# A change to a kernel

A Trainium2 kernel in Tile. Each change is traced through the code before it is run; then its result is given, and at the end why.

## The inputs

From the reference program:

~~~python
D_MODEL = 1024
BATCH = 1
SEQ = 2048
DEPTH = 1
HGRN_KDIM = 128
HGRN_VDIM = 128
HGRN_HEADS = D_MODEL // HGRN_KDIM
HGRN_WIDTH = HGRN_HEADS * HGRN_KDIM
GLA_CHUNK = 64
SG_CHUNK = 128
SG_GROUP_CH = 128
SG_GROUPS = D_MODEL // SG_GROUP_CH
SG_WIDTH = SG_GROUPS * SG_GROUP_CH
IN_SPLITS = (HGRN_WIDTH, HGRN_WIDTH, HGRN_WIDTH, HGRN_WIDTH, HGRN_WIDTH,
             SG_WIDTH, SG_WIDTH, SG_WIDTH, D_MODEL, D_MODEL)
IN_WIDTH = 5 * HGRN_WIDTH + 3 * SG_WIDTH + 2 * D_MODEL
RMS_EPS = 1e-6
LN_EPS = 1e-5
LB_FLOOR = 1e-20
kernel_name = "hgrn2_spatial_gating_hybrid_encoder"
_drawn_inputs = setup_inputs
def setup_inputs(seed: int = 0) -> dict:
    key = jax.random.key(seed)
    ks = jax.random.split(key, 16)
    f32 = jnp.float32
    x = jax.random.normal(ks[0], (BATCH, SEQ, D_MODEL), f32)
    norm_w = 1.0 + 0.05 * jax.random.normal(ks[1], (DEPTH, D_MODEL), f32)
    w_in = jax.random.normal(ks[2], (DEPTH, D_MODEL, IN_WIDTH), f32) * D_MODEL ** -0.5
    lower_bounds = 0.1 * jax.random.normal(ks[3], (DEPTH, 2, HGRN_WIDTH), f32)
    gnorm_w = 1.0 + 0.05 * jax.random.normal(ks[4], (DEPTH, HGRN_VDIM), f32)
    ln_w = 1.0 + 0.05 * jax.random.normal(ks[5], (DEPTH, SG_WIDTH), f32)
    ln_b = 0.02 * jax.random.normal(ks[6], (DEPTH, SG_WIDTH), f32)
    w_s = jax.random.normal(ks[7], (DEPTH, SG_GROUPS, SG_CHUNK, SG_CHUNK), f32) * SG_CHUNK ** -0.5
    b_s = 1.0 + 0.1 * jax.random.normal(ks[8], (DEPTH, SG_GROUPS, SG_CHUNK), f32)
    w_proj_a = jax.random.normal(ks[9], (DEPTH, HGRN_WIDTH, D_MODEL), f32) * HGRN_WIDTH ** -0.5
    w_proj_b = jax.random.normal(ks[10], (DEPTH, SG_WIDTH, D_MODEL), f32) * SG_WIDTH ** -0.5
    w_out = jax.random.normal(ks[11], (DEPTH, D_MODEL, D_MODEL), f32) * D_MODEL ** -0.5
    final_norm_w = 1.0 + 0.05 * jax.random.normal(ks[12], (D_MODEL,), f32)
    return {"x": x, "norm_w": norm_w, "w_in": w_in, "lower_bounds": lower_bounds,
            "gnorm_w": gnorm_w, "ln_w": ln_w, "ln_b": ln_b, "w_s": w_s, "b_s": b_s,
            "w_proj_a": w_proj_a, "w_proj_b": w_proj_b, "w_out": w_out,
            "final_norm_w": final_norm_w}
def setup_inputs(seed=0):
    import zlib
    import numpy as np
    out = dict(_drawn_inputs(seed))
    spreads = {}
    factors = {'gnorm_w': 3.749, 'ln_w': 5.637, 'ln_b': 26.586, 'b_s': 3.136}
    for name, (base, spread) in spreads.items():
        noise = np.random.default_rng([zlib.crc32(name.encode()), seed]).standard_normal(out[name].shape)
        drawn = base * np.exp(spread * noise) if base else spread * noise
        out[name] = __import__('jax').numpy.asarray(drawn.astype(out[name].dtype))
    for name, factor in factors.items():
        out[name] = (out[name] * factor).astype(out[name].dtype)
    return out
~~~

## The kernel

This version passes the check below. Parts that the changes do not touch are left out, as marked.

~~~python
import math
from contextlib import ExitStack
from functools import partial
import concourse.bass as bass
import concourse.tile as tile
from concourse import mybir
from concourse._compat import with_exitstack
from concourse.masks import make_identity, make_lower_triangular, make_upper_triangular
F32 = mybir.dt.float32
F16 = mybir.dt.float16
BF16 = mybir.dt.bfloat16
I32 = mybir.dt.int32
# ... lines 13 to 23 left out
NSEG = 4
SEG = 512
# ... lines 26 to 38 left out
class Trunk:
# ... lines 40 to 46 left out
    def consts(self):
        nc, tc, ctx = self.nc, self.tc, self.ctx
        c = self.c = ctx.enter_context(tc.tile_pool(name="consts", bufs=1))
        self.sm = ctx.enter_context(tc.tile_pool(name="small", bufs=4))
# ... lines 51 to 60 left out
    def scale_x(self):
# ... lines 62 to 64 left out
        with tc.tile_pool(name="ctmp", bufs=1) as ct:
# ... lines 66 to 73 left out
            pb = self.pg.tile([P, 1], F32, name="pb", tag="misc")
            nc.tensor.matmul(pb, self.ones[0:1, :], m1, start=True, stop=True)
            t = ct.tile([P, 1], F32, name="nwm")
            nc.vector.tensor_scalar(out=t, in0=pb, scalar1=1e-30, scalar2=2.0 ** -7, op0=ALU.max, op1=ALU.mult)
# ... lines 78 to 103 left out
    def pow2(self, s, inv, ss, room=0):
# ... lines 105 to 109 left out
        nc.vector.tensor_scalar(out=inv, in0=t, scalar1=2.0 ** (64 - 15 + room), scalar2=None,
                                op0=ALU.mult)
        nc.vector.reciprocal(out=s, in_=inv)
    def plan(self):
# ... lines 114 to 118 left out
        self.todo, self.made, self.hooks = todo, [], []
    def unit(self, w, c0, ahead=2):
        while self.todo and len(self.made) < 1 + ahead and not (self.made and len(self.todo[0]) > 2):
            self.made.append((self.todo[0], self.hook(15 * SEG, self.load(*self.todo.pop(0)))))
        what, got = self.made.pop(0)
        assert what[0] is w and what[1] == c0
        return got() if callable(got) else got
    def step(self, most=2):
        if self.made and callable(self.made[-1][1]):
            self.made[-1] = self.made[-1][0], self.made[-1][1]()
        if self.todo and len(self.made) < most:
            self.made.append((self.todo[0], self.load(*self.todo.pop(0))))
    def load(self, w, c0, width=1):
# ... lines 132 to 135 left out
    def halves(self, w, c0, width):
# ... lines 137 to 139 left out
        for i in range(width):
# ... lines 141 to 144 left out
            junk = wt[:, 1] if wt is not None else got[0][1][:, 0]
# ... lines 146 to 150 left out
            got.append((raw, wt, sb))
            yield
        pb = self.pg.tile([P, 1], F32, name="misc")
        for i, (_, _, sb) in enumerate(got):
            for h in range(2):
                nc.tensor.matmul(pb, self.ones16, sb[:, h:h + 1], start=not (i or h), stop=(i == width - 1 and h == 1))
        s = sm.tile([P, 1], F32, name="ws")
        inv = sm.tile([P, 1], F32, name="winv")
        self.pow2(s, inv, pb)
        us = sm.tile([P, 1], F32, name="wus", bufs=12)
        nc.vector.tensor_tensor(out=us, in0=inv, in1=self.isx, op=ALU.mult)
        out = []
        for raw, wt, _ in got:
            if wt is None:
                wt = self.wu.tile([P, 2, K, N], F16, name="wsplit")
            for h in range(2):
                ks = slice(h * K // 2, (h + 1) * K // 2)
                nc.scalar.activation(out=wt[:, 0, ks], in_=raw[:, ks], func=AF.Copy, scale=s)
# ... lines 169 to 172 left out
            out.append(wt)
# ... lines 174 to 186 left out
    def hook(self, cols, f):
        got = []
        def once():
            if not got:
                got.append(f())
            return got[0]
        self.hooks.append((cols, once))
# ... lines 194 to 212 left out
    def x_tile(self, b, j, nwb, xt):
# ... lines 214 to 219 left out
        for i in range(2):
# ... lines 221 to 226 left out
            nc.scalar.activation(out=dst[:, 0, ks, ts], in_=pt, func=AF.Copy, scale=self.sx)
# ... lines 228 to 239 left out
    def phase1(self):
        nc, tc = self.nc, self.tc
        with ExitStack() as es:
            E = es.enter_context
            R = dict(side="right")
# ... lines 245 to 249 left out
            self.gat = E(tc.tile_pool(name="g_at", bufs=5, **R))
# ... lines 251 to 253 left out
            with tc.tile_pool(name="xp", bufs=3) as self.xp:
                first = [self.x_load(0)]
                self.scale_x()
                with tc.high_priority(40):
                    wi = self.load(*self.todo[0])
                for i in range(2):
                    t = self.gat.tile([P, SEG], F32, name="nwb", tag="at")
                    nc.sync.dma_start(out=t, in_=self.nw[i * SEG:(i + 1) * SEG].partition_broadcast(P))
                    nwb.append(t)
                for b in range(NSEG):
                    for j in range(4):
                        self.x_tile(b, j, nwb, first.pop() if first else self.x_load(4 * b + j))
                        if j == 1 and b == 0:
                            with tc.high_priority(40):
                                self.made.append((self.todo.pop(0), wi()))
                                wi = self.unit(self.w_in, C_I, ahead=0)
                                vt[0] = self.v_seg(0, *wi, range(1))
                        elif j % 2:
# ... lines 272 to 278 left out
            for d in range(2):
# ... lines 280 to 282 left out
                self.wd1.append(w1)
                f1 = c1.tile([P, SEG], F32, name=f"df_{d}")
                nc.gpsimd.memset(f1, 0.0)
                self.df.append(f1)
                m = c1.tile([P, P], F32, name=f"mask_{d}")
                (make_upper_triangular if d == 0 else make_lower_triangular)(nc, m, 1.0, True)
                self.mask.append(m)
            state, last, of, late, outs = None, None, [None] * NSEG, None, None
# ... lines 291 to 295 left out
            def finish(seg, cols=6 * SEG):
                nonlocal last, outs
                h, hh, d, s, ops, v = seg
                if last:
                    last()
# ... lines 301 to 310 left out
                last = states = self.hook(cols, go)
# ... lines 312 to 345 left out
            for t in range(2):
                self.first.append(self.pin.tile([P, SEG], F32, name="pin"))
# ... lines 348 to 352 left out
    def v_seg(self, b, wt, us, js=range(2), v=None):
        v = self.gv.tile([P, 4, U], F32, name="vt") if v is None else v
        for j in js:
            ps = self.pin.tile([P, 2, U], F32, name="pin")
            self.proj_tm(ps, wt, 2 * b + j)
            self.nc.scalar.activation(out=v[:, 2 * j:2 * j + 2, :], in_=ps, func=AF.Copy, scale=us)
        return v
    def q_seg(self, h, hh, s, wt, us):
# ... lines 361 to 364 left out
        nc.scalar.activation(out=sg, in_=ps, func=AF.Sigmoid, scale=us)
# ... lines 366 to 371 left out
    def gla_operands(self, h, hh, d, s, wt, us, q):
# ... lines 373 to 379 left out
        nc.scalar.activation(out=fz[:, 1:SEG + 1], in_=ps, func=AF.Sigmoid, scale=us)
        kk = gt.tile([P, SEG], F32, name="kk")
        nc.scalar.activation(out=kk, in_=ps, func=AF.Sigmoid, scale=nus)
# ... lines 383 to 410 left out
        first, last = (0, 1) if d == 0 else (1, 0)
        kt = gt.tile([P, 2, 6, 64], F32, name="kt")
        kh, wh = (z.rearrange("p (m n b c) -> p m n b c", m=2, b=2, c=64) for z in (kk, w))
        for dst, b in ((kt[:, :, 0:2], first), (kt[:, :, 2 + last::2], last)):
            nc.vector.tensor_tensor(out=dst, in0=kh[:, :, :, b], in1=wh[:, :, :, b], op=ALU.mult)
        fe2 = fe.rearrange("p (n b) -> p n b", b=2)
        nc.vector.tensor_tensor(out=kt[:, :, 2 + first::2], in0=kt[:, :, 0:2],
                                in1=fe2[:, :, last:last + 1].rearrange("p (m n) b -> p m n b", m=2)
# ... lines 419 to 421 left out
        nc.vector.tensor_tensor(out=e8[:, :, last], in0=fe2[:, :, 0], in1=fe2[:, :, 1], op=ALU.mult)
# ... lines 423 to 428 left out
    def gla_scores(self, d, kt, ff, at):
        nc, gt = self.nc, self.gt
        first, last = (0, 1) if d == 0 else (1, 0)
# ... lines 432 to 435 left out
        lr = slice(64 * last, 64 * last + 64)
        q2 = ff.rearrange("p (n t) -> p n t", t=P)
        keys = lambda n, b: kt[:, n // 2].rearrange("p b c -> p (b c)")[:, P * b:P * (b + 1)]
        for what, n in ((1, 0), (2, 0), (1, 1), (2, 1), (1, 2), (2, 2), (1, 3), (0, 0), (2, 3), (0, 2)):
            if what == 0:
                nc.tensor.matmul(s1[:, n:n + 2], keys(n, 0), q2[:, n:n + 2, fr], start=True, stop=True)
            elif what == 1:
# ... lines 443 to 454 left out
        if d == 0:
            at = self.gat.tile([P, 4, P], F32, name="at")
        with self.tc.high_priority(URGENT):
            nc.scalar.activation(out=ks, in_=pk, func=AF.Copy)
        if d == 0:
            first_half(at[fr, :, fr])
            nc.vector.tensor_tensor(out=at[:, :, lr], in0=s2,
                                    in1=m[:, lr].unsqueeze(1).to_broadcast([P, 4, 64]), op=ALU.mult)
        else:
# ... lines 464 to 466 left out
            nc.scalar.activation(out=at[fr, :, lr], in_=s2[fr], func=AF.Copy)
            for z in (fr, lr):
                nc.vector.tensor_tensor(out=at[z, :, z], in0=at[z, :, z], in1=ad[z], op=ALU.add)
        return at, ks
    def gla_states(self, hh, d, ks, e8, v, st):
        nc = self.nc
        last = 1 - d
# ... lines 474 to 479 left out
        for n in order:
            sn = self.gs.tile([P, P], F32, name="st")
            with self.tc.high_priority(URGENT):
                if st is None:
                    nc.vector.tensor_copy(out=sn, in_=pu[:, n, :])
                else:
                    nc.vector.scalar_tensor_tensor(out=sn, in0=st, scalar=e8[:, n, last:last + 1],
                                                   in1=pu[:, n, :], op0=ALU.mult, op1=ALU.add)
            st = sn
            states.append(sn)
        return states
    def gla_outputs(self, hh, d, at, o_st, q0, v, states):
# ... lines 492 to 495 left out
        for n, st in zip(order, states):
            if d:
                nc.tensor.matmul(po[:, n, :], at[:, n, :], v[:, n, hs], start=True, stop=(st is None))
            if st is not None:
                nc.tensor.matmul(po[:, n, :], q0[:, n * P:(n + 1) * P], st, start=(d == 0), stop=True)
        begin = states[0] is None
# ... lines 502 to 542 left out
    def z_sums(self, raw, tmp, s3=True, part=(0, 1)):
        tt = lambda out, x, y, op: self.nc.vector.tensor_tensor(out=out, in0=x, in1=y, op=op)
        a11, a21, a12, a22 = (raw[:, i] for i in range(4))
        if 0 in part:
# ... lines 547 to 549 left out
        if 1 in part:
            tt(tmp[:, 1], a21, a11, ALU.subtract)
            tt(tmp[:, 2], a12, tmp[:, 1], ALU.subtract)
    def xa(self, p, part, i, k):
        if part in (S1, S2, S4):
            return self.xs[p][k // 2][:, i, (S1, S2, S4).index(part), k % 2]
        return self.xT[2 * p + (part in (A22, S3))][:, i, 2 * k + (part in (A12, A22))]
    class Make:
        def __init__(self, tr, src, rt, scale, kind):
            self.tr, self.nc, self.src, self.rt, self.kind = tr, tr.nc, src, rt, kind
            self.s, self.inv = scale or (None, None)
        def load(self):
# ... lines 562 to 564 left out
        def need(self):
            if self.tmp is None:
                self.tmp = self.rt.tile([P, 3, SEG], F32, name="tmp")
        def square(self):
            self.need()
            sm, tr = self.tr.sm, self.tr
            ss = sm.tile([P, 2], F32, name="wss2")
            junk = self.tmp.rearrange("p i n -> p (i n)").bitcast(F16)
            for h in range(2):
                self.nc.scalar.activation(out=junk[:, 1024 * h:1024 * h + 1024], in_=self.raw[:, h],
                                          func=AF.Square, accum_out=ss[:, h:h + 1])
            self.sb = sm.tile([P, 2], BF16, name="wsb2")
            self.nc.gpsimd.tensor_copy(out=self.sb, in_=ss)
        def scale(self):
            self.s, self.inv = self.tr.scale([self.sb[:, i:i + 1] for i in range(2)], ("ws7", "winv7"), 12)
        def sums(self, i):
            self.need()
            if self.kind == "z":
                return self.tr.z_sums(self.raw.rearrange("p h (i t) -> p (h i) t", i=2), self.tmp, part=(i,))
            b11, b12, b21, b22 = self.blocks
            t2, t3, t4 = (self.tmp[:, j] if len(b11.shape) == 2 else
                          self.tmp[:, j].rearrange("p (k n) -> p k n", n=P) for j in range(3))
            sub = lambda out, x, y: self.nc.vector.tensor_tensor(out=out, in0=x, in1=y, op=ALU.subtract)
            if i == 0:
                sub(t3, b22, b12)
                sub(b12, b12, b11)
            else:
                sub(t2, b22, b12)
                sub(t4, b21, t2)
# ... lines 594 to 599 left out
        def split(self, i, pool=None):
            if i == 0:
                self.t = pool[0].tile([P, 2, 7 * SEG], F16, name="seven", tag=pool[1])
            at = (slice(0, 1024), slice(1024, 2048), slice(2048, 2816), slice(2816, 3584))[i]
            src = (self.flat[:, at] if i < 2 else
                   self.tmp.rearrange("p i n -> p (i n)")[:, at.start - 2048:at.stop - 2048])
            self.tr.split([self.t[:, a, at] for a in range(2)], src, self.s)
    def split(self, out, src, s):
        nc = self.nc
        nc.scalar.activation(out=out[0], in_=src, func=AF.Copy, scale=s)
        nc.vector.scalar_tensor_tensor(out=out[1], in0=src, scalar=s, in1=out[0], op0=ALU.mult, op1=ALU.subtract)
    def scale(self, sums, names, bufs):
        nc, sm = self.nc, self.sm
        pb = self.px()[:, 0, 0:1] if self.pq else self.pg.tile([P, 1], F32, name="misc")
        for i, sb in enumerate(sums):
            nc.tensor.matmul(pb, self.ones16, sb, start=(i == 0), stop=(i == len(sums) - 1))
        s = sm.tile([P, 1], F32, name=names[0], bufs=min(bufs, 3))
        inv = sm.tile([P, 1], F32, name=names[1], bufs=bufs)
        self.pow2(s, inv, pb, room=1)
        return s, inv
    def px(self):
        return self.pq.tile([P, 4, P], F32, name="px", bufs=2)
    def make_w(self, w, c0, u, rt, scale=None):
        wide = scale is not None
# ... lines 624 to 631 left out
        return self.Make(self, src, rt, scale, "wide" if wide else "unit")
    @staticmethod
    def wblock(t, i, part, k):
        if part in (T2, T3, T4):
            return t[:, i, 2048:].rearrange("p (j k n) -> p j k n", j=3, k=4)[:, part - T2, k]
        return t[:, i, 0:2048].rearrange("p (h k c n) -> p h k c n", h=2, k=4, c=2)[:, part // 2, k, part % 2]
    def seven(self, side, mm, su, take, lone=False):
# ... lines 639 to 641 left out
        def copy(ps):
            t = self.zs.tile([P, SEG], F32, name="zs")
            self.nc.scalar.activation(out=t, in_=ps, func=AF.Copy, scale=su)
# ... lines 645 to 668 left out
    def mm12(self, ps, lhs, rhs, start):
        nc = self.nc
        for k in range(4):
            for n, (x, y) in enumerate(((0, 0), (0, 1), (1, 0))):
                nc.tensor.matmul(ps, lhs(x, k), rhs(y, k), start=start and not (k or n),
                                 stop=k == 3 and n == 2, skip_group_check=True)
    def side_by_side(self, gens, slots):
        for n in range(7):
            for g in gens:
                next(g)
            for f in slots.get(n, ()):
                f()
    def alone(self, g, slots, whole=False):
        for n in range(8 if whole else 7):
            if n != 2:
                next(g)
            elif self.tail:
                next(self.tail)
                self.tail = None
            for f in slots.get(n, ()):
                f()
        self.tail = None if whole else g
    def value(self, ps, su, more):
        if more is not None:
            self.nc.vector.scalar_tensor_tensor(out=more, in0=ps, scalar=su, in1=more, op0=ALU.mult, op1=ALU.add)
        return more
    def func(self, out, ps, su, more, func):
        if more is None:
            self.nc.scalar.activation(out=out, in_=ps, func=func, scale=su)
# ... lines 698 to 705 left out
    def values(self):
# ... lines 707 to 719 left out
        def norm(t, u, ps):
# ... lines 721 to 724 left out
            nc.scalar.activation(out=v, in_=ps, func=AF.Gelu_apprx_tanh, scale=vus[u] if st.get("late") else wv[u][1])
# ... lines 726 to 752 left out
        right = dict(side="right", reuse_waits="tile")
# ... lines 754 to 758 left out
        self.own = [self.make_w(*x) for x in self.x_units()]
        first, second = self.own[0:2]
        for t in range(early, NT):
# ... lines 762 to 767 left out
            if t == 11:
                first.load()
            elif t == 12:
                first.square()
            elif t == 13:
                first.scale()
                first.sums(0)
                first.sums(1)
            elif t == 14:
                for i in range(4):
                    first.split(i, self.w7)
        second.load()
        second.square()
        second.scale()
        second.sums(0)
        second.sums(1)
# ... lines 784 to 793 left out
    def unit7(self, r):
        m = self.own[r]
        us = self.sm.tile([P, 1], F32, name="us7", bufs=6)
        self.nc.gpsimd.tensor_tensor(out=us, in0=m.inv, in1=self.isx, op=ALU.mult)
        return m.t, us
    def own_slots(self, r):
        a, b = self.own[r + 1], self.own[r + 2]
# ... lines 801 to 803 left out
        return {0: [lambda: half(0)], 1: [lambda: half(1), b.load], 3: [b.square], 4: [b.scale],
                5: [lambda: b.sums(0)], 6: [lambda: b.sums(1)]}
    def branch_b(self):
        nc, tc, sm = self.nc, self.tc, self.sm
        with ExitStack() as es:
# ... lines 809 to 816 left out
            def weigh(at):
                t = vl.tile([P, SEG], F32, name="vl")
                nc.sync.dma_start(out=t, in_=self.w_out[P * (at // 2):P * (at // 2 + 1),
                                                        SEG * (at % 2):SEG * (at % 2 + 1)])
                nc.scalar.activation(out=t, in_=t, func=AF.Square, accum_out=self.wss[:, at:at + 1])
            for u in range(4):
# ... lines 823 to 835 left out
                def values(p):
                    unit = self.unit7(2 * u)
                    def take(i, j, ps, more):
                        v = self.value(ps, unit[1], more)
                        t = self.zs.tile([P, SEG], F32, name="zs") if v is None else v
                        self.func(t, ps, unit[1], v, AF.Gelu_apprx_tanh)
                        yt = y[p, i, j].rearrange("p n t -> p (n t)")
                        nc.vector.tensor_tensor(out=yt, in0=yt, in1=t, op=ALU.mult)
                    return self.x_group(p, p, unit, take)
                def gates(p):
                    unit = self.unit7(2 * u + 1)
                    def take(i, j, ps, more):
                        yt = y[p, i, j].rearrange("p n t -> p (n t)")
                        sg = self.silu7(ps, unit[1], more)
                        nc.vector.tensor_tensor(out=yt, in0=yt, in1=sg, op=ALU.mult)
                        self.keep(0, p, u, i, j, yt, sg)
                    return self.x_group(p, p, unit, take)
                slots = self.own_slots(2 * u)
                todo = list(order)
                if u == 0:
                    slots.setdefault(0, []).append(lambda: self.mixing_bias(0, wsT, bsb))
                    slots.setdefault(6, []).append(lambda: self.mixing_bias(1, wsT, bsb))
                for n in (1, 1, 2, 2, 3, 3, 4, 5):
                    slots.setdefault(n, []).append(lambda: mix(*todo.pop(0)))
                self.side_by_side([values(p) for p in range(2)], slots)
                assert not todo
                slots = self.own_slots(2 * u + 1)
                for n in range(4):
                    slots.setdefault(n + 2, []).append(lambda at=4 * u + n: weigh(at))
                self.side_by_side([gates(p) for p in range(2)], slots)
    def silu7(self, ps, su, more):
        nc = self.nc
        v = self.value(ps, su, more)
        sg = self.zs.tile([P, SEG], F32, name="zs")
        self.func(sg, ps, su, v, AF.Sigmoid)
        if v is None:
            nc.vector.scalar_tensor_tensor(out=sg, in0=ps, scalar=su, in1=sg, op0=ALU.mult, op1=ALU.mult)
        else:
            nc.vector.tensor_tensor(out=sg, in0=v, in1=sg, op=ALU.mult)
        return sg
    def keep(self, kind, p, u, i, j, y, junk):
        nc = self.nc
        nc.sync.dma_start(out=self.y_d[kind][p][u][:, j, i], in_=y)
        at = 4 * u + 2 * j + i
        nc.scalar.activation(out=junk, in_=y, func=AF.Square, accum_out=self.yss[kind][p][:, at:at + 1])
    def z_scale(self, kind, p):
        nc, sm = self.nc, self.sm
        s1 = sm.tile([P, 1], F32, name="zss")
        nc.vector.tensor_reduce(out=s1, in_=self.yss[kind][p], op=ALU.add, axis=AX.X)
        sb = sm.tile([P, 1], BF16, name="zsb")
        nc.gpsimd.tensor_copy(out=sb, in_=s1)
        self.zscale[kind, p] = self.scale([sb], ("zs7", "zinv7"), 8)
    def make_z(self, kind, p, k, rt):
        src = lambda raw: self.nc.sync.dma_start(out=raw, in_=self.y_d[kind][p][k].rearrange("p h i t -> p h (i t)"))
        return self.Make(self, src, rt, self.zscale.get((kind, p)), "z")
    def merge_gates(self):
        nc, tc = self.nc, self.tc
        right = dict(side="right", reuse_waits="tile")
        self.w7b = self.ctx.enter_context(tc.tile_pool(name="w7b", bufs=1, **right)), "w7b"
        with ExitStack() as es:
            left = lambda name, bufs: es.enter_context(tc.tile_pool(name=name, bufs=bufs, reuse_waits="tile"))
            rt2, self.zs = left("rt2", 1), left("zs", 10)
            extra = [("wa", u) for u in range(4)] + [(("zb", p), k) for p in range(2) for k in range(4)] + \
                    [("wo", u) for u in range(4)]
            made = {}
            def out_scale():
                s1 = self.sm.tile([P, 1], F32, name="zss")
                nc.vector.tensor_reduce(out=s1, in_=self.wss, op=ALU.add, axis=AX.X)
                sb = self.sm.tile([P, 1], BF16, name="zsb")
                nc.gpsimd.tensor_copy(out=sb, in_=s1)
                self.out_scale = self.scale([sb], ("wos", "woinv"), 1)
            def begin(e):
                what, u = e
                if what == "wa":
                    m = self.make_w(self.w_proj_a, 0, u, rt2)
                elif what == "wo":
                    m = self.make_w(self.w_out, 0, u, rt2, self.out_scale)
                else:
                    if u == 0:
                        self.z_scale(0, what[1])
# ... lines 916 to 925 stand in the diff
            def end(e, i):
                m = made[e]
                for j in (2 * i, 2 * i + 1):
                    m.split(j, self.w7b)
                if i:
                    d = self.dram.tile([P, 2, 7 * SEG], F16, name=f"kept_{len(self.kept)}")
                    nc.sync.dma_start(out=d, in_=m.t)
                    self.kept[e] = d, m.inv
            begin(extra[0])
            for v in range(8):
                mat, u = v // 4, v % 4
                slots = self.own_slots(8 + v)
                add = lambda n, f: slots.setdefault(n, []).append(f)
                if v == 1:
# ... lines 940 to 945 stand in the diff
                        add((at + 1) % 7, partial(end, what, 0))
                        add((at + 1) % 7, partial(end, what, 1))
                        if e + 1 < len(extra):
                            add((at + 1) % 7, partial(begin, extra[e + 1]))
                def gate(p):
                    unit = self.unit7(8 + v)
                    def take(i, j, ps, more):
                        t = self.value(ps, unit[1], more)
                        g = self.zs.tile([P, SEG], F32, name="zs") if t is None else t
                        self.func(g, ps, unit[1], t, AF.Sigmoid)
                        nc.sync.dma_start(out=self.sg_d[mat][p][u][:, j, i], in_=g)
                    return self.x_group(p, p, unit, take)
                self.side_by_side([gate(p) for p in range(2)], slots)
        self.w7c = self.ctx.enter_context(tc.tile_pool(name="w7c", bufs=1, **right)), "w7c"
    def branch_a(self):
        nc = self.nc
        self.zs = self.ctx.enter_context(self.tc.tile_pool(name="zsz", bufs=10, reuse_waits="tile"))
        self.turns = []
        own, side, self.tail = self.own, 0, None
# ... lines 965 to 971 stand in the diff
            m = pb[i]
            slots = {3: [lambda: m.split(0, pools[i]), lambda: m.split(1)], 4: [lambda: m.split(2), lambda: m.split(3)]}
            if i:
                slots.update({0: [m.scale], 1: [lambda: m.sums(0), lambda: m.sums(1)]})
            if i < 3:
                slots[3].append(pb[i + 1].load)
                slots[6] = [pb[i + 1].square]
            return slots
        unit, z = {}, []
# ... lines 981 to 995 stand in the diff
        return z, lambda: make_pb(3)
    def late_turn(self, most=0):
        while len(self.turns) > most:
            self.turns.pop(0)()
    def ga_group(self, side, p, u, unit):
        nc = self.nc
        def turn(o, sg, i, j):
            pt = self.px()
            for n in range(4):
                nc.tensor.transpose(pt[:, n, :], o[:, n, :], self.ident)
            y = o.rearrange("p n t -> p (n t)")
            nc.vector.scalar_tensor_tensor(out=y, in0=pt.rearrange("p n t -> p (n t)"), scalar=self.gw, in1=sg,
                                           op0=ALU.mult, op1=ALU.mult)
            self.keep(1, p, u, i, j, y, sg)
        def take(i, j, ps, more):
            b, h = 2 * p + i, 2 * u + j
            o = self.zs.tile([P, 4, P], F32, name="zs")
            nc.sync.dma_start(out=o, in_=self.o_d[4 * b:4 * b + 4, h].rearrange("c p v -> p c v"))
            self.turns.append(partial(turn, o, self.silu7(ps, unit[1], more), i, j))
            self.late_turn(2)
        return self.x_group(side, p, unit, take, True)
    def load_z(self, key, k):
        d, _ = self.kept[key, k]
        pool = next(self.z_from)
        t = pool[0].tile([P, 2, 7 * SEG], F16, name="seven", tag=pool[1])
        self.nc.sync.dma_start(out=t, in_=d)
        return t
    def load_w(self, key, u):
        d, inv = self.kept[key, u]
        t = self.w_pools[u][0].tile([P, 2, 7 * SEG], F16, name="seven", tag=self.w_pools[u][1])
        self.nc.sync.dma_start(out=t, in_=d)
        return t, inv
    def unscale(self, inv, winv):
        su = self.sm.tile([P, 1], F32, name="su", bufs=3)
        self.nc.gpsimd.tensor_tensor(out=su, in0=inv, in1=winv, op=ALU.mult)
        return su
    def final(self, z, last):
        nc = self.nc
# ... lines 1034 to 1050 stand in the diff
                        self.z_scale(*zk)
                        for m in mk:
                            m.s, m.inv = self.zscale[zk]
# ... lines 1054 to 1060 stand in the diff
                            if u == 0:
                                add(at, scale)
                            add(at, lambda m=m: m.split(0, next(self.z_from)))
                        else:
                            add(at, lambda m=m, k=k: m.split(k - 1))
                        if k == 2 and u < 3:
                            add(at, mk[u + 1].load)
                if u == 3 and order[n]:
                    early = self.make_z(*order[n], 0, self.rt)
                    add(4, early.load)
                def load(k, v):
                    W[v] = self.load_w(("wa", "wo")[k], v)
                if kind < 2:
                    if W[u] is None:
                        W[u] = self.pb[3].t, self.pb[3].inv
                    if n == 2 and u == 0:
                        add(3, partial(load, 0, 3))
                    if p and u:
                        add(3, partial(load, kind, u - 1))
                    g = self.branch(self.side, kind, p, u, z, W[u])
                else:
                    g = self.output(self.side, p, u, z, W)
                whole = (n, u) in ((3, 3), (5, 3))
                self.alone(g, slots, whole)
                self.side ^= 1
                if (n, u) == (3, 3):
                    self.late_turn()
                    load(1, 3)
                if mk:
                    zn.append(mk[u].t)
            z = zn
    def branch(self, side, kind, p, u, z, w):
        nc = self.nc
        t, winv = w
        su = self.unscale(self.zscale[kind, p][1], winv)
        def load(d, i, j):
            got = self.zs.tile([P, SEG], F32, name="zs")
            nc.sync.dma_start(out=got, in_=d[p][u][:, j, i])
            return got
        def take(i, j, ps, more):
            m = load(self.sg_d[kind], i, j)
            o = load(self.mb_d, i, j) if kind else None
            if more is None:
                nc.vector.scalar_tensor_tensor(out=m, in0=ps, scalar=su, in1=m, op0=ALU.mult, op1=ALU.mult)
            else:
                self.value(ps, su, more)
            self.late_turn()
            self.turns.append(partial(finish, i, j, more, m, o))
        def finish(i, j, more, m, o):
            if more is not None:
                nc.vector.tensor_tensor(out=m, in0=more, in1=m, op=ALU.mult)
            if kind:
                nc.vector.tensor_tensor(out=m, in0=m, in1=o, op=ALU.add)
                self.keep(2, p, u, i, j, m, o)
            else:
                nc.sync.dma_start(out=self.mb_d[p][u][:, j, i], in_=m)
        def mm(ps, n, start):
            x, y = PRODUCTS[n]
            self.mm12(ps, lambda i, k: self.wblock(t, i, y, k), lambda i, k: z[k][:, i, SEG * x:SEG * (x + 1)], start)
        return self.seven(side, mm, su, take, (kind, p, u) != (1, 1, 3))
    def output(self, side, p, t, z, W):
        nc, sm = self.nc, self.sm
        su = self.unscale(self.zscale[2, p][1], W[0][1])
        row = lambda i: slice(SEG * (2 * p + i) + P * t, SEG * (2 * p + i) + P * (t + 1))
        cols = lambda j: slice(SEG * j, SEG * (j + 1))
        xo, sq = {}, sm.tile([P, 4], F32, name="osq", bufs=2)
        def take(i, j, ps, more):
            x = xo[i, j] = self.zs.tile([P, SEG], F32, name="zs")
            nc.sync.dma_start(out=x, in_=self.x[row(i), cols(j)])
            if more is None:
                nc.vector.scalar_tensor_tensor(out=x, in0=ps, scalar=su, in1=x, op0=ALU.mult, op1=ALU.add)
                more = self.zs.tile([P, SEG], F32, name="zs")
            else:
                self.value(ps, su, more)
                nc.vector.tensor_tensor(out=x, in0=x, in1=more, op=ALU.add)
            s = sq[:, 2 * i:2 * i + 2]
            nc.scalar.activation(out=more, in_=x, func=AF.Square, accum_out=s[:, j:j + 1])
            if (i, 1 - j) not in xo:
                return
            nc.gpsimd.tensor_tensor(out=s[:, 0:1], in0=s[:, 0:1], in1=s[:, 1:2], op=ALU.add)
# ... lines 1141 to 1165 left out
    def exact(self):
# ... lines 1167 to 1169 left out
        with ExitStack() as es:
# ... lines 1171 to 1173 left out
            own = self.wu, self.sm
            self.sm = sm = E(tc.tile_pool(name="x_sm", bufs=4))
            self.wu = E(tc.tile_pool(name="x_wu", bufs=3))
            for hp in range(H // 2):
                wi, ui = self.load(self.w_in, C_I + U * hp)()
                for pr in range(NP):
# ... lines 1180 to 1182 left out
                    nc.scalar.activation(out=v, in_=ps, func=AF.Copy, scale=ui)
                    nc.sync.dma_start(out=v_d[2 * pr:2 * pr + 2, :, U * hp:U * (hp + 1)]
                                      .rearrange("c p n -> p c n"), in_=v)
                for d, base in enumerate((C_FF, C_FB, C_Q)):
                    wt, us = self.load(self.w_in, base + U * hp)()
# ... lines 1188 to 1190 left out
                    for hh in range(2):
                        h = 2 * hp + hh
                        for s in range(NSEG):
# ... lines 1194 to 1197 left out
                            nc.scalar.activation(out=a, in_=ps, func=AF.Sigmoid, scale=us)
# ... lines 1199 to 1207 left out
                            nc.scalar.activation(out=k, in_=ps, func=AF.Sigmoid, scale=neg)
# ... lines 1209 to 1211 left out
        self.wu, self.sm = own
        with ExitStack() as es:
# ... lines 1214 to 1217 left out
            for d in range(2):
                nc.vector.memset(S, 0.0)
                with tc.For_i(0, NT, 1) as it:
                    c = it if d == 0 else NT - 1 - it
                    blk = []
                    for i in (0, 1 + 2 * d, 2 + 2 * d):
# ... lines 1224 to 1226 left out
                        blk.append(b)
# ... lines 1228 to 1260 left out
    def run(self):
# ... lines 1262 to 1284 left out
        self.pq = ctx.enter_context(tc.tile_pool(name="p_q", bufs=1, space=PSUM, reuse_waits="tile"))
# ... lines 1286 to 1288 left out
        z, last = self.branch_a()
# ... lines 1290 to 1292 left out
        self.final(z, last)
# ... lines 1294 to 1296 left out
_OUT = (T, D)
def kernel(**inputs):
# ... lines 1299 to 1319 left out
    for name, a in lay:
        a = np.ascontiguousarray(a)
        arrays[f"in_{name}_dram"] = a
        args.append(nc.dram_tensor(f"in_{name}_dram", a.shape, mybir.dt.from_np(a.dtype), kind="ExternalInput").ap())
    args.append(nc.dram_tensor("out_0_dram", _OUT, F32, kind="ExternalOutput").ap())
# ... lines 1325 to 1328 left out
~~~

## The check

Each version is built for the chip and then run in the instruction-level simulator with its race detector on. The run must end, and the outputs must be finite and agree with the reference within bounds. A version can fail by a data race, a semaphore race, a deadlock, NaN or inf, wrong values, a read of memory that it has not written, or a refusal by the build. The simulator fills memory that was never written with NaN and refuses most reads of bytes that still belong to an earlier tile. Tile gives a tile its slot at its first write; tiles of one tag take their slots in the order in which the code first writes them, while other ready work may be reordered; a deadlock over slots is found when the kernel is built. The race detector takes semaphore waits and drains, with what follows from them, as order. Queue order serves between TensorE's matmuls and transposes, except in the row-tile case below; on another engine it does not order a compute instruction's write after an earlier compute instruction's read, whatever the distance. It also counts as data races, when nothing orders them, two engines on one PSUM bank and 32-partition quadrant, reads included; two matmuls from different row tiles of one tiling mode into one bank and quadrant; and two Pool instructions in which different Q7 cores both read or both write the same 16 partitions, the cores being counted from each operand's start partition. A wait on an engine's compute instruction covers its earlier compute instructions. Most reads of SBUF or PSUM bytes last written under another tensor's name are refused, padding included.

## Change 1, to the kernel above

~~~diff
--- before.py
+++ after.py
@@ -916,10 +916,12 @@
                     m = self.make_z(0, what[1], u, rt2)
                 m.load()
                 made[e] = m
+            def square(e):
+                if made[e].inv is None:
+                    made[e].square()
             def weigh(e):
                 m = made[e]
                 if m.inv is None:
-                    m.square()
                     m.scale()
                 m.sums(0)
                 m.sums(1)
@@ -940,6 +942,8 @@
                     add(2, out_scale)
                 for e, what in enumerate(extra):
                     at = 2 + 7 * e // 2
+                    if (at - 1) // 7 == v:
+                        add((at - 1) % 7, partial(square, what))
                     if at // 7 == v:
                         add(at % 7, partial(weigh, what))
                     if (at + 1) // 7 == v:
@@ -965,7 +969,7 @@
         pools = self.w_pools = (self.w7, self.w7, self.w7c, self.w7b)
         pb = self.pb = [self.make_w(self.w_proj_b, 0, u, self.rt) for u in range(4)]
         def pre(m):
-            return {2: [m.load], 4: [m.square], 5: [m.scale], 6: [lambda: m.sums(0), lambda: m.sums(1)]}
+            return {4: [m.square], 5: [lambda: m.sums(0), lambda: m.sums(1)], 6: [m.scale]}
         def split(m, pool):
             return {0: [lambda: m.split(0, pool), lambda: m.split(1)], 1: [lambda: m.split(2), lambda: m.split(3)]}
         def make_pb(i):
@@ -981,15 +985,19 @@
         for p in range(2):
             for u in range(4):
                 slots = {}
+                def part(u=u):
+                    z.append(self.load_z(("zb", 0), u))
                 if p == 0:
                     unit[u] = self.unit7(16 + u)
                     if u < 3:
                         slots.update(split(own[17 + u], pools[u + 1]))
-                        slots.update(pre(own[18 + u] if u < 2 else pb[0]))
-                elif u == 0:
-                    slots = {3: [lambda: z.extend(self.load_z(("zb", 0), k) for k in range(4))]}
-                else:
+                        m = own[18 + u] if u < 2 else pb[0]
+                        slots.update(pre(m))
+                        slots[1].append(m.load)
+                elif u:
                     slots = make_pb(u - 1)
+                if p:
+                    slots.setdefault(2 + (not u), []).append(part)
                 self.alone(self.ga_group(side, p, u, unit[u]), slots)
                 side ^= 1
         self.side = side
@@ -1034,17 +1042,22 @@
         W = {u: (self.pb[u].t, self.pb[u].inv) if u < 3 else None for u in range(4)}
         order = ((1, 0), (1, 1), (2, 0), (2, 1), None, None)
         zn = early = None
+        over = {}
         for n in range(6):
             kind, p, zk = n // 2, n % 2, order[n - 1] if n else None
             mk, zn = [], []
             if zk:
                 mk = [early] + [self.make_z(*zk, k, self.rt) for k in range(1, 4)]
             for u in range(4):
-                slots = last() if n == 0 and u == 0 else {}
-                add = lambda at, f: slots.setdefault(at, []).append(f)
+                slots, over = dict(over), {}
+                if n == 0 and u == 0:
+                    slots = last()
+                def add(at, f, slots=slots, over=over):
+                    (slots if at < 7 else over).setdefault(at % 7, []).append(f)
                 if n == 0 and u == 0:
                     add(3, self.late_turn)
-                    add(3, lambda: zn.extend(self.load_z(("zb", 1), k) for k in range(4)))
+                if n == 0:
+                    add(2 + (not u), lambda zn=zn, u=u: zn.append(self.load_z(("zb", 1), u)))
                 if mk:
                     m = mk[u]
                     def scale(zk=zk, mk=mk):
@@ -1054,7 +1067,9 @@
                     def begin(m=m):
                         m.sums(0)
                         m.sums(1)
-                    for k, at in enumerate(((2, 4, 5, 6, 6), (2, 2, 3, 4, 5), (2, 2, 3, 4, 5), (1, 1, 2, 3, 4))[u]):
+                    for k, at in enumerate((((2, 4, 5, 6, 6), (2, 2, 3, 4, 5), (2, 2, 3, 4, 5), (1, 1, 2, 3, 4)),
+                                            ((2, 6, 7, 8, 8), (4, 4, 5, 6, 6), (2, 2, 3, 4, 4), (1, 1, 2, 3, 4)))
+                                           [n > 2][u]):
                         if k == 0:
                             add(at, begin)
                         elif k == 1:
~~~

### Trace

1. The diff in order.
 - Hunk 1, `merge_gates`: `m.square()` leaves `weigh` for a new `square(e)`. It touches `rt2` tag `tmp`, and `wss2` and `wsb2` in `sm`.
 - Hunk 2 puts `square` in slot `at - 1`.
 - Hunk 3, `pre`: square at 4, sums at 5, scale at 6. The load leaves slot 2.
 - Hunk 4, `branch_a`: `m.load` goes to the end of slot 1, and the four `load_z(("zb", 0), k)` calls spread over u = 0..3 of p = 1.
 - Hunk 5, `final`: a dictionary `over` carries work with `at >= 7` into the next group, and the `zb` 1 loads spread over u.
 - Hunk 6: a second table of slot numbers for n > 2.

2. Hunks 1 and 2: does any square come before its load? `at = 2 + 7 * e // 2` gives 2, 5, 9, 12, 16, and finally 54 for e = 15. `begin(extra[0])` runs before the loop, and square 0 runs at step 1. `begin(extra[1])` runs at step 3 and its square at 4. `begin(extra[2])` runs at 6 and its square at 8. `begin(extra[3])` runs at 10 and its square at 11. Consecutive `at` differ by 3 or 4, so square(e+1) comes one or two steps after begin(e+1). Each lookup `made[e]` therefore finds its entry.

3. Could the earlier `need()` take the single `tmp` slot of `rt2` while the previous tile is still used? The last readers of `tmp` are `split(2)` and `split(3)`, called by `end(e-1, 1)`. That sits at `at + 1` of e-1, in the same slot as `begin(e)` and ahead of it. Square(e) is later, so the slot request follows all uses of the old tile and makes no cycle. The junk write is followed by `sums`, which rewrites the same tile in `weigh`; Tile tracks that write after write.

4. Which entries square at all? `wa` entries have `inv` None until `scale`. `zb` entries take `zscale`, computed in `begin` at u == 0. `wo` entries are made at e = 12 and later, after `out_scale` in v = 1. The test therefore selects e = 0..3. `wsb2` has the pool's 4 buffers; one extra unit and one own unit (square at 3, scale at 4) hold at most two. No slot cycle arises.

5. Hunk 3: does `sums` need the scale, or spoil what the scale reads? `sums(0)` does `sub(t3, b22, b12)` and `sub(b12, b12, b11)` in place on raw. `scale` reads only `self.sb`, produced by `square` at slot 4 from the intact raw. `sums(1)` writes `t2` and `t4` and reads `b22`, `b12`, `b21`; none of these needs `s`. `split` needs `s`, and runs at slots 0 and 1 of the next group, or for `pb[0]` at p = 1, u = 1, slots 3 and 4. All are after slot 6. The arithmetic is the same.

6. Moved load: `slots.update(split(...))` creates keys 0 and 1, `pre(m)` adds 4, 5, 6, and `slots[1].append(m.load)` puts the load after `split(2)` and `split(3)`. Raw of the previous unit is read last by `split(1)` in slot 0, and its `tmp` by slot 1's splits. With a single raw buffer the load only waits for finished readers. The variable `m` is rebound each trip, but `m.load` is a bound method and `pre` has its own `m`.

7. Hunk 4, z parts. For p = 1, u = 0, the `elif u` is false, so `slots` is empty and gets `part` at 3. For u = 1, 2, 3, `make_pb(u - 1)` gives a dictionary and `part` goes to slot 2. `alone` runs the old tail at n == 2 before the slot functions. `part(u=u)` fixes its index, giving z = k 0, 1, 2, 3, all appended before `branch_a` returns. `ga_group` never reads `z`.

8. Could the `z_from` sequence be mixed up? Its definition is left out. The calls still come as four for `zb` 0, four for `zb` 1, then the splits from n = 1 on, so each tile gets the same pool and tag as before. Each of these calls moves only later, so the previous tenant's readers are still issued earlier. The interleaved `pb` splits name the pools w7, w7c and w7b directly; whether `z_from` shares them is not printed.

9. Hunk 5: closures. `slots, over = dict(over), {}`, then `last()` at the very first group replaces an empty dictionary. `def add(..., slots=slots, over=over)` comes after that, so it binds the live ones. `last()` is `make_pb(3)`: keys 0, 1, 3, 4. The first `zb` 1 load lands in slot 3 after `late_turn`; the others in slot 2 of u = 1..3, after the tail. `zn=zn` binds n = 0's list, full after u = 3, before `z = zn`. The first reader is n = 1.

10. Hunk 6, n = 3, u = 0: (2, 6, 7, 8, 8). Begin is at 2, `scale` then `split(0)` at 6, `split(1)` and `mk[1].load` go to slot 0 of u = 1, and splits 2 and 3 to slot 1. `mk[0].t` exists after slot 6, so `zn.append(mk[u].t)` is valid. For u = 1, begin is at 4: its raw was loaded at 0 and the old `tmp` was last read at 1. Its splits at 4, 5, 6, 6 stay inside. For u = 2, begin at 2 follows `mk[2].load` at 5 of u = 1, and its last splits are at 4. For u = 3, begin is at 1 and the last split at 4; nothing overflows. `early.load` at 4 follows `split(1)` at 2.

11. Does `z_scale` for zk = (2, 0) see all sums? The `keep` calls of n = 2 run through `late_turn` during later takes. The scale moves from slot 4 to slot 6, which issues it only later relative to them. The next keeps write `yss[2][1]`, another tile. `begin` at 2 no longer precedes the scale by only two slots, but it needs no scale.

12. At n = 4 the tail is None after the whole group (3, 3), and `alone` skips n == 2 for the generator but still runs that slot's functions. The overflow of u = 0 is run at u = 1. At n = 5, `mk` is empty and `over` is empty, so nothing is dropped. At n = 3, u = 0, `split(0)` overwrites a z tile of n = 2, whose last reader is the tail at slot 2; slot 6 is after it.

13. Engines and operands are those of the old calls: `square` is ScalarE with a GpSimd SBUF copy, and the scale sum is a matmul into the same `px` tile. No new PSUM access arises. Tile supplies the semaphores.

14. Weighing: the riskiest new access is the deferred split of `mk[0]` across the group border, with `mk[1].load` behind it. It is closed by slots 0 and 1 of u = 1 coming before begin at 4. The residual risk is the unprinted `z_from` pools. The forecast is a pass.

Verdict before the run: it passes the check (chance of passing: 90 in 100).

### Result

The version passed the check. It also gave the right result on a Trainium2 chip.

## Why change 1 passed

A near version read memory that it had not written, or went out of bounds:

~~~text
RuntimeError: Attempt to read data for sbuf tensor seven_27415 (id: 3208) accessed memory that's potentially conflicting with
  - seven_26859 (line 602, id: 3163)
~~~

From that version to this one:

~~~diff
--- before.py
+++ after.py
@@ -970,5 +970,5 @@
         pb = self.pb = [self.make_w(self.w_proj_b, 0, u, self.rt) for u in range(4)]
         def pre(m):
-            return {1: [m.load], 4: [m.square], 5: [lambda: m.sums(0), lambda: m.sums(1)], 6: [m.scale]}
+            return {4: [m.square], 5: [lambda: m.sums(0), lambda: m.sums(1)], 6: [m.scale]}
         def split(m, pool):
             return {0: [lambda: m.split(0, pool), lambda: m.split(1)], 1: [lambda: m.split(2), lambda: m.split(3)]}
@@ -992,5 +992,7 @@
                     if u < 3:
                         slots.update(split(own[17 + u], pools[u + 1]))
-                        slots.update(pre(own[18 + u] if u < 2 else pb[0]))
+                        m = own[18 + u] if u < 2 else pb[0]
+                        slots.update(pre(m))
+                        slots[1].append(m.load)
                 elif u:
                     slots = make_pb(u - 1)
~~~

The two versions differ in slot 1 of the `p == 0` groups in `branch_a`. `split(own[17 + u], pools[u + 1])` fills key 1 with `m.split(2)` and `m.split(3)`, which write columns 2048 to 3584 of the `seven` tile. The deciding rule is Python's: `dict.update` replaces the list under an equal key and does not join it.

In the near version `pre` returned `{1: [m.load], ...}`, so for u = 0, 1, 2 the second `slots.update` threw both splits away. The tile then held only columns 0 to 2048, from `split(0)` and `split(1)`. The later matmul operands of the `T2`, `T3`, `T4` parts read `t[:, i, 2048:]`, bytes that still belonged to the slot's earlier tenant.

The message fits: a read of `seven_27415` met `seven_26859`, both tiles of the name `seven`, whose tag is `pool[1]`. Which unit `seven_27415` is, and that this matmul is the reader, is likely; the message does not name them.

Here `pre` returns only keys 4, 5 and 6, and `slots[1].append(m.load)` adds the load behind the two splits. Both splits therefore run, and the raw and `tmp` readers of the previous unit are issued before the new load. In the passing kernel before the change, `pre` used key 2 for the load, which did not meet key 1.

The trace in hindsight. The forecast was right. Step 6 decided it: it found that split fills keys 0 and 1, that `pre` adds 4, 5, 6, and that the load is appended after `split(2)` and `split(3)`.

Step 8 says "Each of these calls moves only later"; the k = 0 load of each set stays in slot 3 of u = 0, and of the loads only k = 1, 2, 3 move later. Of the `split(0)` calls, those of u = 0 and 1 at n = 3 and 4 move later and the others keep their slots. Steps 8 and 12 rest on the left-out `z_from` sequence for which tile a `split(0)` or `load_z` displaces; the pass settles that doubt for the simulator and the chip run for this program. Step 14 named the deferred split of `mk[0]` as the riskiest access, while the near version's fault was in slot 1 of `branch_a`.

To carry over. When work is moved between slots of dictionaries merged with `update`, list the keys of both sides: an equal key silently drops the earlier list, and a dropped write can show up later as a read of another tile's bytes.
